# A change to a kernel

A Trainium2 kernel in Tile for eight cores. Each change is traced through the code before it is run; then its result is given, and at the end why.

## The inputs

From the reference program:

~~~python
D_MODEL = 1024
BATCH = 1
SEQ = 512
DEPTH = 2
HEAD_DIM = 64
BLOCK = 128
A_HEADS = 8
A_KV_HEADS = 2
WINDOW = 128
B_HEADS = 8
FOX_BIAS_INIT = 3.0
C_HEADS = 8
IDX_HEADS = 4
IDX_DIM = 64
DSA_TOPK_MAX = 256
D_HEADS = 8
MLA_Q_RANK = 256
MLA_KV_RANK = 128
MLA_NOPE = 64
MLA_ROPE = 32
MLA_V = 64
ROPE_THETA = 10000.0
N_EXPERTS = 16
N_GROUPS = 4
EXPERTS_PER_GROUP = N_EXPERTS // N_GROUPS
TOPK_GROUPS = 1
TOPK_EXPERTS = 2
D_FF_EXPERT = 512
LN_EPS = 1e-5
RMS_EPS = 1e-6
ALPHA = (2 * DEPTH) ** 0.25
BETA = (8 * DEPTH) ** -0.25
N_EVEN = (DEPTH + 1) // 2
N_ODD = DEPTH // 2
MIX_WIDTH = A_HEADS * HEAD_DIM + B_HEADS * HEAD_DIM
EVEN_SIZES = (A_HEADS * HEAD_DIM, A_KV_HEADS * HEAD_DIM, A_KV_HEADS * HEAD_DIM,
              B_HEADS * HEAD_DIM, B_HEADS * HEAD_DIM, B_HEADS * HEAD_DIM, B_HEADS)
EVEN_VALUE_SLOTS = (2, 5)
ODD_VALUE_SLOTS = (2,)
kernel_name = 'hybrid_swa_fox_dsa_mla_grouped_moe_deepnorm'
_drawn_inputs = setup_float32
def setup_float32(seed: int = 0) -> dict:
    key = jax.random.key(0)
    ks = jax.random.split(key, 20)
    nrm = lambda k, shape, scale: jax.random.normal(k, shape, jnp.float32) * scale
    even_in, odd_in = sum(EVEN_SIZES), sum(ODD_SIZES)
    ukv_scale = jnp.tile(jnp.concatenate([jnp.ones((MLA_NOPE,), jnp.float32),
                                          jnp.full((MLA_V,), BETA, jnp.float32)]), D_HEADS)
    return {
        'x': nrm(ks[0], (BATCH, SEQ, D_MODEL), 1.0),
        'even_w_in': nrm(ks[1], (N_EVEN, D_MODEL, even_in), D_MODEL ** -0.5) * _col_scale(EVEN_SIZES, EVEN_VALUE_SLOTS),
        'even_b_f': FOX_BIAS_INIT + nrm(ks[2], (N_EVEN, B_HEADS), 0.1),
        'even_sinks': nrm(ks[3], (N_EVEN, A_HEADS), 1.0),
        'odd_w_in': nrm(ks[4], (N_ODD, D_MODEL, odd_in), D_MODEL ** -0.5) * _col_scale(ODD_SIZES, ODD_VALUE_SLOTS),
        'odd_q_norm': 1.0 + nrm(ks[5], (N_ODD, MLA_Q_RANK), 0.02),
        'odd_kv_norm': 1.0 + nrm(ks[6], (N_ODD, MLA_KV_RANK), 0.02),
        'odd_w_uq': nrm(ks[7], (N_ODD, MLA_Q_RANK, D_HEADS * (MLA_NOPE + MLA_ROPE)), MLA_Q_RANK ** -0.5),
        'odd_w_ukv': nrm(ks[8], (N_ODD, MLA_KV_RANK, D_HEADS * (MLA_NOPE + MLA_V)), MLA_KV_RANK ** -0.5) * ukv_scale,
        'w_o': nrm(ks[9], (DEPTH, MIX_WIDTH, D_MODEL), MIX_WIDTH ** -0.5 * BETA),
        'ln_g': 1.0 + nrm(ks[10], (DEPTH, 2, D_MODEL), 0.02),
        'ln_b': nrm(ks[11], (DEPTH, 2, D_MODEL), 0.02),
        'router_w': nrm(ks[12], (D_MODEL, N_EXPERTS), D_MODEL ** -0.5),
        'router_b': nrm(ks[13], (N_EXPERTS,), 0.01),
        'moe_w_gate': nrm(ks[14], (DEPTH, N_EXPERTS, D_MODEL, D_FF_EXPERT), D_MODEL ** -0.5),
        'moe_w_up': nrm(ks[15], (DEPTH, N_EXPERTS, D_MODEL, D_FF_EXPERT), D_MODEL ** -0.5 * BETA),
        'moe_w_down': nrm(ks[16], (DEPTH, N_EXPERTS, D_FF_EXPERT, D_MODEL), D_FF_EXPERT ** -0.5 * BETA),
    }
def setup_float32(seed=0):
    import zlib
    import numpy as np
    out = dict(_drawn_inputs(seed))
    spreads = {}
    factors = {'even_b_f': 56.952,
     'even_sinks': 5.367,
     'odd_q_norm': 8.0,
     'odd_kv_norm': 8.0,
     'odd_w_uq': 2.9}
    for name, (base, spread) in spreads.items():
        noise = np.random.default_rng([zlib.crc32(name.encode()), seed]).standard_normal(out[name].shape)
        drawn = base * np.exp(spread * noise) if base else spread * noise
        out[name] = jnp.asarray(drawn.astype(out[name].dtype))
    for name, factor in factors.items():
        out[name] = (out[name] * factor).astype(out[name].dtype)
    return out
def setup_inputs():
    return {k: jnp.asarray(v).astype(jnp.bfloat16) for k, v in setup_float32(0).items()}
~~~

## The kernel

This version passes the check below. Parts that the changes do not touch are left out, as marked.

~~~python
import contextlib
import numpy as np
import ml_dtypes
from concourse import mybir
import concourse.bass as bass
A = mybir.ActivationFunctionType
O = mybir.AluOpType
X = mybir.AxisListType.X
bf = mybir.dt.bfloat16
f32 = mybir.dt.float32
i32 = mybir.dt.int32
u32 = mybir.dt.uint32
BF = ml_dtypes.bfloat16
CAP = 104
ROWS = 32
THIRDS = (10881, 3627, 1209, 403, 135, 45, 15, 5, 2, 1)
NEG = -1e30
BIG = 2.0 ** 100
ALPHA = 4.0 ** 0.25
RG = [list(range(8))]
DBG = {}
def input_shard_spec():
    ax = ("core_a", "core_b", "hbm")
    return {
        "even_b_f": (None, ax),
        "even_sinks": (None, ax),
        "moe_w_gate": (None, ax, None, None),
        "moe_w_up": (None, ax, None, None),
        "moe_w_down": (None, ax, None, None),
    }
def _consts():
    c = {}
    p = np.arange(128)
    b = np.zeros((128, 1408), np.float32)
    b[:, 0:128] = np.eye(128)
    b[:, 128:256] = np.where(p[None, :] <= p[:, None], 0.0, NEG)
    b[:3, 256:384] = 1.0
    b[:64, 384:448] = np.eye(64)
    b[:64, 448:512] = np.eye(64)
    for j in range(4):
        b[:64, 512 + 128 * j:576 + 128 * j] = -BIG * np.eye(64)
        b[:64, 576 + 128 * j:640 + 128 * j] = -BIG * np.eye(64)
        for e in range(2):
            sl = 2.0 ** -(2 * j + e + 1)
            b[64:66, 512 + 128 * j + 64 * e:576 + 128 * j + 64 * e] = sl
    b[:64, 1024:1152] = np.tile((p[:64, None] < p[None, :64]), (1, 2))
    b[:64, 1152:1280] = 1.0
    b[:, 1280:1408] = p[None, :]
    c["cb"] = b.astype(BF)
    f = np.zeros((128, 640), np.float32)
    f[:, 0:128] = (p[:, None] <= p[None, :])
    f[:, 128:256] = 1.0
# ... lines 53 to 83 left out
    S = np.arange(512)
    mk = np.zeros((8, 128, 512), np.float32)
# ... lines 86 to 88 left out
        mk[r, 64] = S % 256
        mk[r, 65] = 256 * (S // 256)
# ... lines 91 to 97 left out
    for r in range(8):
        rp[r, :, 0:64] = np.tile(ct[:, 64 * r:64 * r + 64], (4, 1))
        rp[r, :, 64:128] = np.tile(st[:, 64 * r:64 * r + 64], (4, 1))
# ... lines 101 to 107 left out
def kernel(tc, ins, outs):
    nc = tc.nc
    V, S, G, PE, SP = nc.vector, nc.scalar, nc.gpsimd, nc.tensor, nc.sync
    out = outs[0]
    C = {k: nc.inline_tensor(np.ascontiguousarray(v), name="kc_" + k) for k, v in _consts().items()}
    pid = SP.partition_id()
    gpid = V.partition_id()
    with tc.sbuf_pool(name="sb", bufs=1) as sb:
# ... lines 116 to 118 left out
        def T(shape, dt, name, tag=None):
            return cur[0].tile(shape, dt, name=name, tag=tag or name)
        def G0(shape, dt, name, tag=None):
            return sb.tile(shape, dt, name=name, tag=tag or name)
        cnt = [0]
        def P(shape=(128, 512), dt=f32):
            cnt[0] += 1
            return pp[0].tile(list(shape), dt, name=f"ps{cnt[0]}", tag="bank")
        def dbg(name, ap):
            if name in DBG:
                SP.dma_start(out=DBG[name][:], in_=ap)
        def mm(o, l, r, s, e, **k):
            PE.matmul(o, l, r, start=s, stop=e, **k)
        evn = [0]
        def evac(o, i):
            evn[0] += 1
            if evn[0] % 2:
                V.tensor_copy(o, i)
            else:
                S.activation(o, i, A.Copy)
        def exch(dst, src, **kw):
            with tc.collective(replica_groups=RG, shared_outs=[dst], sems=1) as cc:
                (recv,) = cc.sems
                inc = cc.remote_dma_broadcast_einops(dst, src, remote_sem=recv, **kw)
                cc.wait_inc(recv, 16, acquire=[dst])
                return cc.last_trigger
        chain = []
        def dep(inst, on, sync=True):
            tc.add_manual_dep(inst.ins, on.ins.name, mybir.DependencyInfo(
                mybir.DependencyClass.Sync if sync else mybir.DependencyClass.NoSync, mybir.DependencyReason.DATA), reason="pace")
        def bulk(o, i, after=None):
            ins_ = SP.dma_start(out=o, in_=i)
            if len(chain) >= 3:
                dep(ins_, chain[-3])
            if after is not None:
                dep(ins_, after)
            chain.append(ins_)
            return ins_
        def exch2(pairs, **kw):
            with tc.collective(replica_groups=RG, shared_outs=[d for d, _ in pairs], sems=len(pairs)) as cc:
                for (d, s_), sem in zip(pairs, cc.sems):
                    cc.remote_dma_broadcast_einops(d, s_, remote_sem=sem, **kw)
                for (d, s_), sem in zip(pairs, cc.sems):
                    cc.wait_inc(sem, 16, acquire=[d])
                return cc.last_trigger
# ... lines 164 to 168 left out
        def warm(n, after=None):
            p = wt[0] or P()
            first = None
            for i in range(n):
                ins_ = PE.matmul(p[:], wz[:, 0:128], wz[:], start=i == 0, stop=i == n - 1)
                first = first or ins_
                if i == 0 and after is not None:
                    dep(ins_, after)
            return first
        mixR = T([128, 8, 64], bf, "mixR")
        pool0 = tc.sbuf_pool(name="sb0", bufs=1)
        p0 = pool0.__enter__()
        xs = p0.tile([128, 4, 1024], bf, name="xs")
        cb = T([128, 1408], bf, "cb")
        SP.dma_start(out=cb[:, 0:512], in_=C["cb"][:, 0:512])
        for j in range(4):
            SP.dma_start(out=xs[:, j, :], in_=ins["x"][0, 128 * j:128 * j + 128, :])
        wl0 = p0.tile([128, 8, 385], bf, name="wl0")
        def wsl(lo, off, n):
            SP.dma_start(out=wl0[:, :, lo:lo + n],
                         in_=ins["even_w_in"][0, :, bass.ds(off, n)].rearrange("(a p) f -> p a f", p=128))
        hk = pid // 4
# ... lines 191 to 195 left out
        bfc = p0.tile([128, 2], bf, name="bfc")
        SP.dma_start(out=bfc[:, 0:1], in_=ins["even_b_f"][0:1, 0:1].broadcast_to([128, 1]))
        SP.dma_start(out=bfc[:, 1:2], in_=ins["even_sinks"][0:1, 0:1].broadcast_to([128, 1]))
        cf = T([128, 640], f32, "cf")
        SP.dma_start(out=cf[:, 0:256], in_=C["cf"][:, 0:256])
        am = p0.tile([128, 256], bf, name="am")
        SP.dma_start(out=am[:], in_=C["am"][bass.ds(pid, 1), :, :].rearrange("a p f -> (a p) f"))
        wsl(256, hk * 64 + 640, 64)
        wsl(320, pid * 64 + 1792, 64)
        SP.dma_start(out=cf[:, 256:640], in_=C["cf"][:, 256:640])
        SP.dma_start(out=cb[:, 512:1408], in_=C["cb"][:, 512:1408])
        xo = T([128, 512], bf, "xo")
        for h in range(2):
            SP.dma_start(out=xo[64 * h:64 * h + 64, :], in_=ins["x"][0, bass.ds(pid * 64, 64), 512 * h:512 * h + 512])
        lng = T([128, 4, 512], bf, "lng")
        lnb = T([128, 4, 512], bf, "lnb")
        for h in range(2):
            sv = lambda a: a[:, :, 512 * h:512 * h + 512].rearrange("l i f -> (l i) f").unsqueeze(0).broadcast_to([64, 4, 512])
            SP.dma_start(out=lng[64 * h:64 * h + 64, :, :], in_=sv(ins["ln_g"]))
            SP.dma_start(out=lnb[64 * h:64 * h + 64, :, :], in_=sv(ins["ln_b"]))
        rw = T([128, 8, 16], bf, "rw")
        SP.dma_start(out=rw[:], in_=ins["router_w"][:, :].rearrange("(a p) e -> p a e", p=128))
        rb = T([128, 16], bf, "rb")
        SP.dma_start(out=rb[:], in_=ins["router_b"][:].unsqueeze(0).broadcast_to([128, 16]))
# ... lines 220 to 223 left out
        WG, WU, WD = [], [], []
        def moe_tiles(l):
            WG.append(T([128, 2, 8, 512], bf, f"wg{l}", tag="wg"))
            WU.append(T([128, 2, 8, 512], bf, f"wu{l}", tag="wu"))
            WD.append(T([128, 2, 4, 1024], bf, f"wd{l}", tag="wd"))
        def moe_pieces(l):
            wg, wu, wd = WG[l], WU[l], WD[l]
            out_ = []
            for e in range(2):
                for q in range(2):
                    out_.append((wg[:, e, 4 * q:4 * q + 4, :], ins["moe_w_gate"][l, e, 512 * q:512 * q + 512, :].rearrange("(a p) f -> p a f", p=128)))
                    out_.append((wu[:, e, 4 * q:4 * q + 4, :], ins["moe_w_up"][l, e, 512 * q:512 * q + 512, :].rearrange("(a p) f -> p a f", p=128)))
            for e in range(2):
                for q in range(2):
                    out_.append((wd[:, e, 2 * q:2 * q + 2, :], ins["moe_w_down"][l, e, 256 * q:256 * q + 256, :].rearrange("(a p) f -> p a f", p=128)))
            return out_
        moe_tiles(0)
        mp0 = moe_pieces(0)
        for o_, i_ in mp0[:2]:
# ... lines 243 to 246 left out
        idd = cb[:, 384:512]
        trid = cb[0:64, 1024:1152]
        onesd = cb[0:64, 1152:1280]
        iot = cb[:, 1280:1408]
        Uf = cf[:, 0:128]
        onesf = cf[:, 128:256]
        pairf = cf[:, 256:384]
        io16 = cf[:, 384:400]
        rsm = cf[:, 400:416]
        mhalf = cf[:, 416:417]
        idf = cf[:, 512:640]
        cur[0] = p0
        caug = T([128, 512], bf, "caug")
        G.memset(caug[:], 0.0)
        ebase = T([128, 4], f32, "ebase")
# ... lines 262 to 275 left out
        def proj(dst, lo, sc):
            p = P()
            for c in range(8):
                mm(p[:], wl0[:, c, lo:lo + 128], xT[:, c, :], c == 0, c == 7)
            S.activation(dst[:], p[:], A.Copy, scale=sc)
# ... lines 281 to 311 left out
        LA, LB = [], [None] * 4
# ... lines 313 to 324 left out
        BL = ((3, pb3, 0), (2, pb20, 0), (0, pb20, 384), (1, pb1, 0))
# ... lines 326 to 346 left out
        PRB = T([128, 1280], bf, "PRB")
        PRA = T([128, 4, 256], bf, "PRA")
        offB = {3: 0, 2: 512, 0: 896, 1: 1024}
        mixp = P()
        def expA(j):
            S.activation(PRA[:, j, 0:LA[j][1]], LA[j][0], A.Exp, bias=rmA[:, j:j + 1], accum_out=rsA[:, j:j + 1])
        def expB(j):
            S.activation(PRB[:, offB[j]:offB[j] + LB[j][1]], LB[j][0], A.Exp, bias=rmB[:, j:j + 1], accum_out=rsB[:, j:j + 1])
# ... lines 355 to 387 left out
        def av(hd, j, t, L):
            lo = 64 * hd
            nb = L[1] // 128
            for b in range(nb):
                mm(mixp[lo:lo + 64, 128 * j:128 * j + 128], vv[:, L[2] + b, lo:lo + 64], t[:, 128 * b:128 * b + 128], b == 0, b == nb - 1, skip_group_check=True)
# ... lines 393 to 406 left out
        def oproj(chunks, wo):
            p = P()
            n = len(chunks)
            first = None
            for i, (lh, wc) in enumerate(chunks):
                for h in range(2):
                    ins_ = PE.matmul(p[64 * h:64 * h + 64, :], lh, wo[:, wc, 512 * h:512 * h + 512], start=i == 0, stop=i == n - 1)
                    first = first or ins_
            return p, first
# ... lines 416 to 440 left out
        def lnout(v, rstd, gi, dst):
            return V.scalar_tensor_tensor(dst, v, rstd, lnb[:, gi, :], O.mult, O.add)
        def tr32(src, name):
            pt = [P(), P()]
            for c in range(4):
                PE.transpose(pt[c // 2][:, 128 * (c % 2):128 * (c % 2) + 128], src[:, 128 * c:128 * c + 128], idf)
            return pt
# ... lines 448 to 454 left out
        def gain(l, on):
            cg_ = G0([128, 8, 2], f32, f"cgb{l}")
            gb_ = G0([128, 8, 2, 16], f32, f"gw{l}")
            for i_, src in enumerate((lng, lnb)):
                pt = P((128, 512), bf)
                for c in range(4):
                    ti = PE.transpose(pt[:, 128 * c:128 * c + 128], src[:, 2 * l, 128 * c:128 * c + 128], ident)
                    dep(ti, on[0], False)
                dep(S.activation(cg_[:, :, i_].rearrange("p (h c) -> p h c", h=2), pt[:].rearrange("p (c h t) -> p h c t", c=4, h=2)[:, :, :, 0], A.Copy), on[1], False)
            G.tensor_tensor(gb_[:], rwf[:].unsqueeze(2).broadcast_to([128, 8, 2, 16]), cg_[:].unsqueeze(3).broadcast_to([128, 8, 2, 16]), O.mult)
            gw.append(gb_)
        def gain_red(l):
            gsum = G0([128, 32], f32, f"gsum{l}")
            return gsum, V.reduce_sum(gsum[:], gw[l][:].rearrange("p k a b -> p (a b) k"), axis=X)
        def gain_sums(l, on, gsum):
            ps_ = P()
            dep(PE.matmul(ps_[:, 0:32], onesf, gsum[:], start=True, stop=True), on[0], False)
            sg_ = G0([128, 2, 16], f32, f"sgw{l}")
            si_ = S.activation(sg_[:].rearrange("p a b -> p (a b)"), ps_[:, 0:32], A.Copy)
            if on[1]:
                dep(si_, on[1], False)
            sgw.append(sg_)
# ... lines 477 to 480 left out
            def __init__(self, l):
                self.l = l
            def transposes(self, u, vi):
                self.pt = tr32(u, "r")
                self.xt = T([128, 4, 2, 64], f32, f"xrt{self.l}", tag="xrt")
                self.xfl = self.xt[:].rearrange("p c h t -> p (c h t)")
                V.tensor_copy(self.xfl[:, 0:256], self.pt[0][:, 0:256])
            def logits(self, sqi):
                dep(S.activation(self.xfl[:, 256:512], self.pt[1][:, 0:256], A.Copy), sqi, False)
                warm(1)
                self.lg = P()
                for i, k in enumerate((0, 4, 1, 5, 2, 6, 3, 7)):
                    for h in range(2):
                        mm(self.lg[64 * h:64 * h + 64, 0:16], self.xt[:, k % 4, k // 4, :], gw[self.l][:, k, 0, :], i == 0, i == 7)
            def finish(self, mean, rstd):
                l = self.l
                nz = T([128, 16], f32, f"nz{l}", tag="nz")
                V.scalar_tensor_tensor(nz[:], sgw[l][:, 0, :], mean, self.lg[:, 0:16], O.mult, O.subtract)
                V.scalar_tensor_tensor(nz[:], nz[:], rstd, sgw[l][:, 1, :], O.mult, O.subtract)
                return nz
        def moe(l, xb, nz, xb_out, later, xres, hook=None):
# ... lines 502 to 505 left out
            def t16(nm, w=16, dt=f32):
                return T([128, w], dt, nm + n, tag=nm)
# ... lines 508 to 559 left out
            MU = T([64, 192], bf, f"MU{l}", tag="MU")
# ... lines 561 to 574 left out
            def over(dense, sa, sx, g2h):
# ... lines 576 to 615 left out
                ST = T([128, 8, 64], bf, f"STo{l}", tag="ST")
# ... lines 617 to 643 left out
            EQ = T([64, 2, 16, 16], bf, f"EQ{l}", tag="EQ")
# ... lines 645 to 658 left out
            HT = []
            for e in range(2):
# ... lines 661 to 676 left out
                if e == 0:
# ... lines 678 to 685 left out
                    ST = T([128, 2, 2, 128], bf, f"ST{l}", tag="ST")
# ... lines 687 to 697 left out
            Y = [T([128, 1024], bf, f"y{l}{e}", tag=f"y{e}") for e in range(2)]
            part = T([128, 2, 1024], bf, f"part{l}", tag="part")
            rcv = T([128, 2, 2, 512], bf, f"rcv{l}", tag="rcvc")
            def down(e, h):
                py = P()
                for f in range(4):
                    mm(py[0:CAP, :], HT[e][:, f, :], wd[:, e, f, 512 * h:512 * h + 512], f == 0, f == 3)
                if e == 1:
                    V.tensor_scalar(Y[e][0:CAP, 512 * h:512 * h + 512], py[0:CAP, :], 0.5, None, O.mult)
                else:
                    S.activation(Y[e][0:CAP, 512 * h:512 * h + 512], py[0:CAP, :], A.Copy, scale=0.5)
            def comb(h):
                for b in range(2):
                    pr = P()
                    for e in range(2):
                        mm(pr[:], ST[0:CAP, e, b, :], Y[e][0:CAP, 512 * h:512 * h + 512], e == 0, e == 1)
                    if b == 0:
                        V.tensor_copy(part[:, b, 512 * h:512 * h + 512], pr[:])
                    else:
                        S.activation(part[:, b, 512 * h:512 * h + 512], pr[:], A.Copy)
# ... lines 718 to 745 left out
            for h in range(2):
                for b in range(2):
                    ins_ = PE.matmul(p[64 * h:64 * h + 64, :], Bm[:, b, :], rcv[:, h, b, :], start=b == 0, stop=b == 1)
                    fi = fi or ins_
            return p, fi
        cur[0] = sb
        pool0.__exit__(None, None, None)
        pool1 = tc.sbuf_pool(name="sb1", bufs=1, reuse_waits="tile")
        pool1_t = cur[0] = pool1.__enter__()
        w1 = T([128, 8, 1380], bf, "w1")
        wuq = T([128, 2, 768], bf, "wuq")
        wukv = T([128, 1024], bf, "wukv")
        mk = T([128, 512], bf, "mk")
        rp = T([128, 128], f32, "rp")
        gcb = T([128, 3], bf, "gcb")
        gcol = T([128, 3], f32, "gcol")
        rtk = T([64, 64], f32, "rtk")
        wrr = T([128, 2, 2, 8, 32], bf, "wrr")
        wukT = T([128, 4, 128], bf, "wukT")
        def load_e1(after):
            for o_, i_ in mp0[5:]:
                bulk(o_, i_, after)
            for k in range(3):
                load_w1(k)
        def load_w1(k, after=None):
            bulk(w1[:, 2 * k:2 * k + 2, :], ins["odd_w_in"][0, 256 * k:256 * k + 256, :].rearrange("(a p) f -> p a f", p=128), after)
        def load_l1(after):
# ... lines 773 to 775 left out
            small = []
            small.append(SP.dma_start(out=gcb[:, 0:1], in_=ins["odd_kv_norm"][0:1, :].rearrange("o p -> p o")))
            for a in range(2):
                small.append(SP.dma_start(out=gcb[:, 1 + a:2 + a], in_=ins["odd_q_norm"][0:1, 128 * a:128 * a + 128].rearrange("o p -> p o")))
            small.append(SP.dma_start(out=rtk[:], in_=C["rt"][bass.ds(pid, 1), :, :].rearrange("a p f -> (a p) f")))
            small.append(SP.dma_start(out=mk[:], in_=C["mk"][bass.ds(pid, 1), :, :].rearrange("a p f -> (a p) f")))
            small.append(SP.dma_start(out=rp[:], in_=C["rp"][bass.ds(pid, 1), :, :].rearrange("a p f -> (a p) f")))
            for s_ in small:
                dep(s_, after)
        def prep_l1(on):
            dep(S.activation(gcol[:], gcb[:], A.Copy), on[0], False)
            uqv = wuq[:].rearrange("p a (h x) -> p a h x", h=8)
            ukv = wukv[:].rearrange("p (h x) -> p h x", h=8)
            pt = P()
            for j in range(4):
                for e in range(2):
                    dep(PE.matmul(pt[64 * e:64 * e + 64, 128 * j:128 * j + 128], ukv[:, 2 * j + e, 0:64], ident, start=True, stop=True, skip_group_check=True), on[1], False)
            S.activation(wukT[:].rearrange("p a b -> p (a b)"), pt[:], A.Copy)
            for a in range(2):
                S.activation(wrr[:, a, 0, :, :], uqv[:, a, :, 64:96], A.Copy)
                S.activation(wrr[:, a, 1, :, 0:16], uqv[:, a, :, 80:96], A.Copy)
                S.activation(wrr[:, a, 1, :, 16:32], uqv[:, a, :, 64:80], A.Copy)
        cur[0] = sb
        p, fi = oproj([(mixR[:, r, :], r) for r in range(8)], wo0)
        for o_, i_ in mp0[2:5]:
            bulk(o_, i_, fi)
        gain_sums(0, (fi, None), gsum0)
        warm(2)
# ... lines 804 to 820 left out
        cp.__exit__(None, None, None)
        cw = tc.psum_pool(name="psW", bufs=1, reuse_waits="tile")
        psW = cw.__enter__()
        cx = tc.psum_pool(name="psX", bufs=1, reuse_waits="tile")
        psX = cx.__enter__()
        cl = tc.psum_pool(name="psL", bufs=4, reuse_waits="tile")
        psL = cl.__enter__()
        cg = tc.psum_pool(name="psG", bufs=2, reuse_waits="tile")
        pp[0] = cg.__enter__()
        wt[0] = psX.tile([128, 512], f32, name="wd", tag="wd")
        def L(nm):
            return psL.tile([128, 512], f32, name=nm, tag="lg")
        pt = [L("ptm0"), L("ptm1")]
# ... lines 834 to 840 left out
        def xk(k):
            return xt[:, k % 4, k // 4, :]
        def xkk(k):
            return (xt if k < 8 else xtl)[:, k % 4, (k % 8) // 4, :]
# ... lines 845 to 860 left out
        for h in range(4):
            for k in range(8):
                mm(pqi[64:128, 64 * h:64 * h + 64], w1[:, k, 640 + 64 * h:704 + 64 * h], xk(k), k == 0, k == 7, skip_group_check=True)
        for k in range(8):
            for h in range(2):
                mm(pqi[64 * h:64 * h + 64, 256:258], xk(k), w1[:, k, 960 + h:964:2], k == 0, k == 7, skip_group_check=True)
        qiT = T([128, 256], bf, "qiT")
        G.memset(qiT[0:64, :], 0.0)
        S.activation(qiT[64:128, :], pqi[64:128, 0:256], A.Copy)
        wi = T([128, 2], f32, "wi")
        mz = T([128, 512], bf, "mz")
        G.memset(mz[64:128, :], 0.0)
        wii = S.activation(wi[:], pqi[:, 256:258], A.Copy)
        for k in range(4):
            bulk(wo1[:, 2 * k:2 * k + 2, :], ins["w_o"][1, 256 * k:256 * k + 256, :].rearrange("(r p) n -> p r n", p=128), wii)
        dep(S.activation(mz[0:64, :], mk[0:64, :], A.Copy), wii, False)
        lmi = [None]
        def lat_mm(k):
            mm(pkq[0:64, 0:160], xkk(k), w1[:, k % 8, 1220:1380], k == 0, k == 15)
            lmi[0] = PE.matmul(pkq[64:128, 0:256], xkk(k), w1[:, k % 8, 964:1220], start=k == 0, stop=k == 15)
        for k in range(8):
            lat_mm(k)
        kAv = kvA[:].rearrange("p r a t -> p a r t")
        psc = [L("psc0"), L("psc1")]
        for q in range(2):
            mm(psc[q][:], qiT[:, 128 * q:128 * q + 128], kAv[:, 0, :, :], True, True)
        for k in range(8, 16):
            lat_mm(k)
        prep_l1((wii, lmi[0]))
        sct0 = G0([128, 512], f32, "sct0", tag="y0")
        sct1 = G0([128, 512], f32, "sct1", tag="y1")
        S.activation(sct0[:], psc[0][:], A.Relu)
        rl = S.activation(sct1[:], psc[1][:], A.Relu)
        s0i = V.scalar_tensor_tensor(sct0[:], sct0[:], wi[:, 0:1], mz[:], O.mult, O.add)
        V.scalar_tensor_tensor(sct0[:], sct1[:], wi[:, 1:2], sct0[:], O.mult, O.add)
        sco = T([64, 512], bf, "sco")
        V.tensor_tensor(sco[:], sct0[0:64, :], sct0[64:128, :], O.add)
        pq1 = L("pq1")
        for h in range(8):
            for k in range(8):
                mm(pq1[0:64, 64 * h:64 * h + 64], w1[:, k, 64 * h:64 * h + 64], xk(k), k == 0, k == 7, skip_group_check=True)
        sqj = T([128, 256], bf, "sqj")
        ss = T([128, 2], f32, "ss")
        dep(S.activation(sqj[0:64, 0:128], pkq[0:64, 0:128], A.Square, accum_out=ss[0:64, 0:1]), rl, False)
        S.activation(sqj[64:128, :], pkq[64:128, 0:256], A.Square, accum_out=ss[64:128, 0:1])
        krs = T([64, 2, 32], f32, "krs")
        S.activation(krs[:, 0, :], pkq[0:64, 128:160], A.Copy)
        S.activation(krs[:, 1, 0:16], pkq[0:64, 144:160], A.Copy)
        S.activation(krs[:, 1, 16:32], pkq[0:64, 128:144], A.Copy)
        ssi = V.tensor_scalar(ss[:, 1:2], ss[:, 0:1], cf[:, 490:491], cf[:, 491:492], O.mult, O.add)
        G.tensor_tensor(ss[:, 1:2], ss[:, 1:2], mhalf, O.pow)
        krf = T([64, 2, 32], f32, "krf")
        dep(ssi, s0i, False)
        G.tensor_tensor(krf[:].rearrange("p a b -> p (a b)"), krs[:].rearrange("p a b -> p (a b)"), rtk[:], O.mult)
        kn = T([64, 256], f32, "kn")
        G.tensor_tensor(kn[:, 128:256].rearrange("p (a b) -> p a b", a=4), krf[:, 0, :].unsqueeze(1).broadcast_to([64, 4, 32]),
                        krf[:, 1, :].unsqueeze(1).broadcast_to([64, 4, 32]), O.add)
        S.activation(kn[:, 0:128], pkq[0:64, 0:128], A.Copy, scale=ss[0:64, 1:2])
        ptk = P()
        warm(3, rl)
        for i in range(2):
            PE.transpose(ptk[:, 64 * i:64 * i + 64], kn[:, 128 * i:128 * i + 128], idf[0:64, 0:64])
# ... lines 923 to 926 left out
        kvl = V.tensor_tensor(kv2[:, 3, :], ptk[:, 64:128], kv2[:, 1, :], O.subtract)
# ... lines 928 to 940 left out
        qcT = T([128, 512], bf, "qcT")
# ... lines 942 to 947 left out
        pn_ = P()
        for j in range(4):
            i = 0
            for a in range(2):
                for hl in range(2):
                    for e in range(2):
                        h = 2 * j + e
                        mm(pn_[64 * e:64 * e + 64, 64 * j:64 * j + 64], wuq[:, a, 96 * h:96 * h + 64], cqh[:, hl, a, :], i == 0, i == 3, skip_group_check=True)
                    i += 1
        qnh = T([128, 2, 4, 64], bf, "qnh")
        qn0 = qnh[:, 0, :, :].rearrange("p a b -> p (a b)")
        S.activation(qn0, pn_[:, 0:256], A.Copy)
        V.tensor_tensor(qnh[:, 1, :, :].rearrange("p a b -> p (a b)"), pn_[:, 0:256], qn0, O.subtract)
        prp = psW.tile([128, 512], f32, name="prp", tag="pw")
        for j in range(4):
            for i in range(2):
                t_ = 0
                for a in range(2):
                    for hl in range(2):
                        for rep in range(2):
                            mm(prp[64 * rep:64 * rep + 64, 128 * j + 64 * i:128 * j + 64 * i + 64],
                               wrr[:, a, i, 2 * j:2 * j + 2, :].rearrange("p a b -> p (a b)"), cqh[:, hl, a, :], t_ == 0, t_ == 3, skip_group_check=True)
                        t_ += 1
        pa = [P(), P()]
        warm(2)
        for h in range(8):
            e, j = h % 2, h // 2
            for hl in range(2):
                mm(pa[e][:, 64 * j:64 * j + 64], wukT[64 * e:64 * e + 64, j, :], qnh[64 * e:64 * e + 64, hl, j, :], hl == 0, hl == 1)
        qabh = T([128, 4, 2, 64], bf, "qabh")
        qabl = T([128, 4, 2, 64], bf, "qabl")
        for e in range(2):
            pv = pa[e][:, 0:256].rearrange("p (j t) -> p j t", j=4)
            qai = S.activation(qabh[:, :, e, :], pv, A.Copy)
            V.tensor_tensor(qabl[:, :, e, :], pv, qabh[:, :, e, :], O.subtract)
        rt2 = G0([128, 4, 2, 64], f32, "rt2", tag="xrt")
        V.tensor_tensor(rt2[:].rearrange("p j a b -> p j (a b)"), prp[:].rearrange("p (j x) -> p j x", j=4), rp[:].unsqueeze(1).broadcast_to([128, 4, 128]), O.mult)
        qv = T([128, 4, 64], f32, "qv")
        G.tensor_tensor(qv[:], rt2[:, :, 0, :], rt2[:, :, 1, :], O.add)
        qvh = T([128, 4, 64], bf, "qvh")
        S.activation(qvh[64:128, :, :], qv[64:128, :, :], A.Copy)
        for e in range(2):
            S.activation(qrp[32 * e:32 * e + 32, :, e, :], qv[32 * e:32 * e + 32, :, :], A.Copy)
        G.tensor_tensor(qrp[64:96, :, 0, :], qv[64:96, :, :], qvh[64:96, :, :], O.subtract)
        V.tensor_tensor(qrp[96:128, :, 1, :], qv[96:128, :, :], qvh[96:128, :, :], O.subtract)
        warm(2, qai)
# ... lines 994 to 998 left out
        ckc = G.tensor_copy(ckt[:], kvB[:, :, 0, :])
        for o_, i_ in moe_pieces(1):
            bulk(o_, i_, ckc)
        mkc = T([128, 512], bf, "mkc")
        mke = T([64, 512], bf, "mke")
        G.tensor_copy(mkc[64:128, :], mk[64:128, :])
        mki = [None]
        def search():
            KK = 128.0
            cn = T([128, 16], f32, "cn")
            jk = T([128, 512], bf, "jk")
            V.tensor_scalar(jk[0:64, :], sco[:], 0.0, 0.0, O.is_ge, O.add, accum_out=cn[0:64, 0:1])
            V.tensor_scalar(cn[0:64, 1:2], cn[0:64, 0:1], KK, -0.5, O.is_ge, O.add)
            sf = T([128, 512], bf, "sf")
            for h in range(2):
                V.tensor_scalar(sf[64 * h:64 * h + 64, :], sco[:], cn[0:64, 1:2], None, O.mult)
                V.tensor_scalar(cn[64 * h:64 * h + 64, 2:3], cn[0:64, 1:2], KK - (513.0 - KK), (KK + 513.0 - KK) / 2, O.mult, O.add)
            cd = T([128, 1], i32, "cd")
            for h in range(2):
                G.memset(cd[64 * h:64 * h + 64, :], THIRDS[0] * 65536 * (h + 1))
            ad = T([128, 1], f32, "adbit")
            ge = T([128, 1], f32, "gebit")
            yield
            for i, b in enumerate(THIRDS):
                ci_ = V.tensor_scalar(jk[:], sf[:], cd[:].bitcast(f32), 0.0, O.is_ge, O.add, accum_out=cn[:, 3:4])
                V.tensor_scalar(ad[:], cd[:], cf[:, 495 + i:496 + i], None, O.add)
                while pend:
                    dep(ci_, pend.pop(), False)
                V.tensor_scalar(ge[:], cn[:, 3:4], cn[:, 2:3], float(b * 65536), O.is_ge, O.mult)
                for h in range(2):
                    V.scalar_tensor_tensor(cd[64 * h:64 * h + 64, :], ge[64 * h:64 * h + 64, :], ad[64 * h:64 * h + 64, :], ge[64 - 64 * h:128 - 64 * h, :], O.add, O.add)
                yield
            th = T([64, 1], f32, "thr")
            thi = V.tensor_scalar(th[:], cd[0:64, :].bitcast(f32), cn[0:64, 1:2], 4.0, O.mult, O.mult)
            yield thi
            gtm = T([64, 512], bf, "gtm")
            eqm = T([64, 512], bf, "eqm")
            V.tensor_scalar(mkc[0:64, :], sco[:], th[:], None, O.is_lt)
            V.tensor_scalar(eqm[:], sco[:], th[:], None, O.is_equal)
            csm = T([64, 512], bf, "csm")
            V.tensor_tensor_scan(csm[:], onesf[0:64, 0:1].broadcast_to([64, 512]), eqm[:], 0.0, O.mult, O.add)
            V.tensor_scalar(gtm[:], sco[:], th[:], 0.0, O.is_gt, O.add, accum_out=cn[0:64, 4:5])
            V.tensor_scalar(cn[0:64, 5:6], cn[0:64, 4:5], -1.0, KK, O.mult, O.add)
            mki[0] = V.scalar_tensor_tensor(mke[:], csm[:], cn[0:64, 5:6], eqm[:], O.is_gt, O.mult)
        PT = {"D": G0([128, 4, 4, 128], bf, "PTD", tag="Sl"), "C": G0([128, 4, 4, 128], bf, "PTC", tag="xg")}
        def sm_max(nm, p, pr):
            m = T([128, 4], f32, f"sm{nm}{pr}")
            mi = V.reduce_max(m[:, 1:2], p[:], axis=X, negate=True)
            if nm == "D":
                pend.append(mi)
            return m
        m_last = [None]
        def sm_exp(nm, p, m, pr):
            e = T([128, 512], bf, f"e{nm}{pr}", tag=f"e{pr}")
            m_last[0] = S.activation(e[:], p[:], A.Exp, bias=m[:, 1:2], accum_out=m[:, 2:3])
            return e
# ... lines 1055 to 1077 left out
        def mkD(p, pr):
            qh = qabh[:, pr, :, :].rearrange("p a b -> p (a b)")
            mm(p[:], qh, kBv[:, 0, :, :], False, False)
            mm(p[:], qh, kBv[:, 2, :, :], False, False)
        def mkD2(p, pr):
            ql = qabl[:, pr, :, :].rearrange("p a b -> p (a b)")
            qr = qrp[:, pr, :, :].rearrange("p a b -> p (a b)")
            mm(p[:], ql, kBv[:, 0, :, :], False, False)
            mm(p[:], qr, kBv[:, 1, :, :], False, False)
            return PE.matmul(p[:], qr, kBv[:, 3, :, :], start=False, stop=True)
        def mkC(p, pr):
            mm(p[:], idd, mk[:], True, False)
            mm(p[:], qcT[:, 128 * pr:128 * pr + 128], kAv[:, 0, :, :], False, False)
        def mkC2(p, pr):
            return PE.matmul(p[:], cb[:, 512 + 128 * pr:640 + 128 * pr], mkc[:], start=False, stop=False)
        def mkC3(p, pr):
            return PE.matmul(p[:], cb[0:64, 512:640], mke[:], start=False, stop=True)
        ukv = wukv[:].rearrange("p (h x) -> p h x", h=8)
        LD = [L(f"LD{i}") for i in range(4)]
        for pr in range(4):
            mm(LD[pr][:], idd, mk[:], True, False)
        pend = [kvl, loi]
        thi = None
        sg = search()
        for _ in range(5):
            next(sg)
        for pr in range(4):
            mkD(LD[pr], pr)
        for pr in range(4):
# ... lines 1107 to 1112 left out
        LC, em_ = [], []
        for pr in range(4):
# ... lines 1115 to 1123 left out
        for v_ in sg:
            thi = v_ or thi
        po = P()
        for b in range(4):
            poi = PE.matmul(po[:], cks[:, b, :], PT["D"][:, b, :, :].rearrange("p a b -> p (a b)"), start=b == 0, stop=b == 3)
        for pr in range(4):
            c2i = mkC2(LC[pr], pr)
            dep(c2i, poi, False)
        gsum1, gri = gain_red(1)
        dep(gri, mki[0], False)
        olT = T([128, 8, 64], bf, "olT")
        S.activation(olT[:].rearrange("p a b -> p (a b)"), po[:], A.Copy)
        pd = P()
        for h in range(8):
            e = h % 2
            pdi = PE.matmul(pd[64 * e:64 * e + 64, 64 * (h // 2):64 * (h // 2) + 64], ukv[:, h, 64:128], olT[:, h, :], start=True, stop=True, skip_group_check=True)
            dep(pdi, c2i, False)
        oD = T([128, 4, 64], bf, "oD")
        S.activation(oD[:].rearrange("p a b -> p (a b)"), pd[:, 0:256], A.Copy)
        oC = T([128, 4, 64], bf, "oC")
        pw = psW.tile([128, 512], f32, name="pw", tag="pw")
        pwi = [pdi]
        def opD(i):
            for h in range(2):
                w_ = PE.matmul(pw[64 * h:64 * h + 64, :], oD[:, i, :], wo1[:, 4 + i, 512 * h:512 * h + 512], start=i == 0, stop=False, skip_group_check=True)
                dep(w_, pwi[0], False)
                pwi[0] = w_
        opD(0)
        opD(1)
        for pr in range(4):
            c3i = mkC3(LC[pr], pr)
            dep(c3i, pwi[0], False)
        pwi[0] = c3i
        opD(2)
        opD(3)
        em_ = []
        for pr in range(4):
            m = sm_max("C", LC[pr], pr)
            em_.append((sm_exp("C", LC[pr], m, pr), m))
        exi = m_last[0]
        po = L("poC")
        def avC(pr):
            for b in range(4):
                for e in range(2):
                    mm(po[64 * e:64 * e + 64, 64 * pr:64 * pr + 64], vcs[:, b, :], PT["C"][:, b, pr, 64 * e:64 * e + 64], b == 0, b == 3, skip_group_check=True)
            V.tensor_copy(oC[:, pr, :], po[:, 64 * pr:64 * pr + 64])
        def opC(pr):
            for h in range(2):
                dep(PE.matmul(pw[64 * h:64 * h + 64, :], oC[:, pr, :], wo1[:, pr, 512 * h:512 * h + 512], start=False, stop=pr == 3, skip_group_check=True), pwi[0], False)
        for pr in range(4):
# ... lines 1174 to 1195 left out
        wt[0] = None
        cp = tc.psum_pool(name="ps2", bufs=8, reuse_waits="tile")
        pp[0] = cp.__enter__()
        p, fi = moe(1, x3, nz, lambda: lnout(v2[:], rstd2, 2, x3[:]), lambda: lnout(v2[:], rstd2, 2, x3f[:]), x3f[:])
# ... lines 1200 to 1211 left out
~~~

## The check

Each version is built for the chip and then run in the instruction-level simulator with its race detector on. The run must end, and the outputs must be finite and agree with the reference within bounds. A version can fail by a data race, a semaphore race, a deadlock, NaN or inf, wrong values, a read of memory that it has not written, or a refusal by the build. The simulator fills memory that was never written with NaN and refuses most reads of bytes that still belong to an earlier tile. Tile gives a tile its slot at its first write; tiles of one tag take their slots in the order in which the code first writes them, while other ready work may be reordered; a deadlock over slots is found when the kernel is built.

## Change 1, to the kernel above

~~~diff
--- before.py
+++ after.py
@@ -31,21 +31,22 @@
 def _consts():
     c = {}
     p = np.arange(128)
-    b = np.zeros((128, 1408), np.float32)
+    b = np.zeros((128, 1664), np.float32)
     b[:, 0:128] = np.eye(128)
     b[:, 128:256] = np.where(p[None, :] <= p[:, None], 0.0, NEG)
     b[:3, 256:384] = 1.0
     b[:64, 384:448] = np.eye(64)
     b[:64, 448:512] = np.eye(64)
     for j in range(4):
-        b[:64, 512 + 128 * j:576 + 128 * j] = -BIG * np.eye(64)
-        b[:64, 576 + 128 * j:640 + 128 * j] = -BIG * np.eye(64)
+        b[:64, 512 + 128 * j:640 + 128 * j] = np.tile(np.eye(64), (1, 2))
         for e in range(2):
             sl = 2.0 ** -(2 * j + e + 1)
             b[64:66, 512 + 128 * j + 64 * e:576 + 128 * j + 64 * e] = sl
     b[:64, 1024:1152] = np.tile((p[:64, None] < p[None, :64]), (1, 2))
     b[:64, 1152:1280] = 1.0
     b[:, 1280:1408] = p[None, :]
+    b[:, 1408:1536] = -BIG * np.tile(np.eye(64), (2, 2))
+    b[:, 1536:1664] = -np.eye(128)
     c["cb"] = b.astype(BF)
     f = np.zeros((128, 640), np.float32)
     f[:, 0:128] = (p[:, None] <= p[None, :])
@@ -179,7 +180,7 @@
         pool0 = tc.sbuf_pool(name="sb0", bufs=1)
         p0 = pool0.__enter__()
         xs = p0.tile([128, 4, 1024], bf, name="xs")
-        cb = T([128, 1408], bf, "cb")
+        cb = T([128, 1664], bf, "cb")
         SP.dma_start(out=cb[:, 0:512], in_=C["cb"][:, 0:512])
         for j in range(4):
             SP.dma_start(out=xs[:, j, :], in_=ins["x"][0, 128 * j:128 * j + 128, :])
@@ -203,7 +204,7 @@
         wsl(256, hk * 64 + 640, 64)
         wsl(320, pid * 64 + 1792, 64)
         SP.dma_start(out=cf[:, 256:640], in_=C["cf"][:, 256:640])
-        SP.dma_start(out=cb[:, 512:1408], in_=C["cb"][:, 512:1408])
+        SP.dma_start(out=cb[:, 512:1664], in_=C["cb"][:, 512:1664])
         xo = T([128, 512], bf, "xo")
         for h in range(2):
             SP.dma_start(out=xo[64 * h:64 * h + 64, :], in_=ins["x"][0, bass.ds(pid * 64, 64), 512 * h:512 * h + 512])
@@ -255,6 +256,7 @@
         rsm = cf[:, 400:416]
         mhalf = cf[:, 416:417]
         idf = cf[:, 512:640]
+        negi = cb[:, 1536:1664]
         cur[0] = p0
         caug = T([128, 512], bf, "caug")
         G.memset(caug[:], 0.0)
@@ -757,6 +759,8 @@
         wukv = T([128, 1024], bf, "wukv")
         mk = T([128, 512], bf, "mk")
         rp = T([128, 128], f32, "rp")
+        mz = T([128, 512], bf, "mz")
+        G.memset(mz[64:128, :], 0.0)
         gcb = T([128, 3], bf, "gcb")
         gcol = T([128, 3], f32, "gcol")
         rtk = T([64, 64], f32, "rtk")
@@ -782,6 +786,7 @@
             small.append(SP.dma_start(out=rp[:], in_=C["rp"][bass.ds(pid, 1), :, :].rearrange("a p f -> (a p) f")))
             for s_ in small:
                 dep(s_, after)
+        wuki = []
         def prep_l1(on):
             dep(S.activation(gcol[:], gcb[:], A.Copy), on[0], False)
             uqv = wuq[:].rearrange("p a (h x) -> p a h x", h=8)
@@ -790,7 +795,7 @@
             for j in range(4):
                 for e in range(2):
                     dep(PE.matmul(pt[64 * e:64 * e + 64, 128 * j:128 * j + 128], ukv[:, 2 * j + e, 0:64], ident, start=True, stop=True, skip_group_check=True), on[1], False)
-            S.activation(wukT[:].rearrange("p a b -> p (a b)"), pt[:], A.Copy)
+            wuki.append(S.activation(wukT[:].rearrange("p a b -> p (a b)"), pt[:], A.Copy))
             for a in range(2):
                 S.activation(wrr[:, a, 0, :, :], uqv[:, a, :, 64:96], A.Copy)
                 S.activation(wrr[:, a, 1, :, 0:16], uqv[:, a, :, 80:96], A.Copy)
@@ -868,8 +873,6 @@
         G.memset(qiT[0:64, :], 0.0)
         S.activation(qiT[64:128, :], pqi[64:128, 0:256], A.Copy)
         wi = T([128, 2], f32, "wi")
-        mz = T([128, 512], bf, "mz")
-        G.memset(mz[64:128, :], 0.0)
         wii = S.activation(wi[:], pqi[:, 256:258], A.Copy)
         for k in range(4):
             bulk(wo1[:, 2 * k:2 * k + 2, :], ins["w_o"][1, 256 * k:256 * k + 256, :].rearrange("(r p) n -> p r n", p=128), wii)
@@ -891,6 +894,7 @@
         sct1 = G0([128, 512], f32, "sct1", tag="y1")
         S.activation(sct0[:], psc[0][:], A.Relu)
         rl = S.activation(sct1[:], psc[1][:], A.Relu)
+        dep(wuki[0], rl, False)
         s0i = V.scalar_tensor_tensor(sct0[:], sct0[:], wi[:, 0:1], mz[:], O.mult, O.add)
         V.scalar_tensor_tensor(sct0[:], sct1[:], wi[:, 1:2], sct0[:], O.mult, O.add)
         sco = T([64, 512], bf, "sco")
@@ -908,10 +912,11 @@
         S.activation(krs[:, 1, 0:16], pkq[0:64, 144:160], A.Copy)
         S.activation(krs[:, 1, 16:32], pkq[0:64, 128:144], A.Copy)
         ssi = V.tensor_scalar(ss[:, 1:2], ss[:, 0:1], cf[:, 490:491], cf[:, 491:492], O.mult, O.add)
-        G.tensor_tensor(ss[:, 1:2], ss[:, 1:2], mhalf, O.pow)
+        pwi_ = G.tensor_tensor(ss[:, 1:2], ss[:, 1:2], mhalf, O.pow)
         krf = T([64, 2, 32], f32, "krf")
         dep(ssi, s0i, False)
-        G.tensor_tensor(krf[:].rearrange("p a b -> p (a b)"), krs[:].rearrange("p a b -> p (a b)"), rtk[:], O.mult)
+        krfi = G.tensor_tensor(krf[:].rearrange("p a b -> p (a b)"), krs[:].rearrange("p a b -> p (a b)"), rtk[:], O.mult)
+        dep(krfi, pwi_, False)
         kn = T([64, 256], f32, "kn")
         G.tensor_tensor(kn[:, 128:256].rearrange("p (a b) -> p a b", a=4), krf[:, 0, :].unsqueeze(1).broadcast_to([64, 4, 32]),
                         krf[:, 1, :].unsqueeze(1).broadcast_to([64, 4, 32]), O.add)
@@ -957,7 +962,8 @@
         qnh = T([128, 2, 4, 64], bf, "qnh")
         qn0 = qnh[:, 0, :, :].rearrange("p a b -> p (a b)")
         S.activation(qn0, pn_[:, 0:256], A.Copy)
-        V.tensor_tensor(qnh[:, 1, :, :].rearrange("p a b -> p (a b)"), pn_[:, 0:256], qn0, O.subtract)
+        PE.matmul(pn_[:, 0:256], negi, qn0, start=False, stop=True, skip_group_check=True)
+        S.activation(qnh[:, 1, :, :].rearrange("p a b -> p (a b)"), pn_[:, 0:256], A.Copy)
         prp = psW.tile([128, 512], f32, name="prp", tag="pw")
         for j in range(4):
             for i in range(2):
@@ -979,7 +985,9 @@
         for e in range(2):
             pv = pa[e][:, 0:256].rearrange("p (j t) -> p j t", j=4)
             qai = S.activation(qabh[:, :, e, :], pv, A.Copy)
-            V.tensor_tensor(qabl[:, :, e, :], pv, qabh[:, :, e, :], O.subtract)
+        for e in range(2):
+            PE.matmul(pa[e][:, 0:256], negi, qabh[:, :, e, :], start=False, stop=True, skip_group_check=True)
+            S.activation(qabl[:, :, e, :], pa[e][:, 0:256].rearrange("p (j t) -> p j t", j=4), A.Copy)
         rt2 = G0([128, 4, 2, 64], f32, "rt2", tag="xrt")
         V.tensor_tensor(rt2[:].rearrange("p j a b -> p j (a b)"), prp[:].rearrange("p (j x) -> p j x", j=4), rp[:].unsqueeze(1).broadcast_to([128, 4, 128]), O.mult)
         qv = T([128, 4, 64], f32, "qv")
@@ -999,9 +1007,11 @@
         ckc = G.tensor_copy(ckt[:], kvB[:, :, 0, :])
         for o_, i_ in moe_pieces(1):
             bulk(o_, i_, ckc)
-        mkc = T([128, 512], bf, "mkc")
-        mke = T([64, 512], bf, "mke")
-        G.tensor_copy(mkc[64:128, :], mk[64:128, :])
+        ltm = T([128, 256], bf, "ltm")
+        mke = T([128, 256], bf, "mke")
+        sch = T([128, 256], bf, "sch")
+        for h in range(2):
+            dep(S.activation(sch[64 * h:64 * h + 64, :], sco[:, 256 * h:256 * h + 256], A.Copy), cqi, False)
         mki = [None]
         def search():
             KK = 128.0
@@ -1009,6 +1019,7 @@
             jk = T([128, 512], bf, "jk")
             V.tensor_scalar(jk[0:64, :], sco[:], 0.0, 0.0, O.is_ge, O.add, accum_out=cn[0:64, 0:1])
             V.tensor_scalar(cn[0:64, 1:2], cn[0:64, 0:1], KK, -0.5, O.is_ge, O.add)
+            S.activation(cn[64:128, 1:2], cn[0:64, 1:2], A.Copy)
             sf = T([128, 512], bf, "sf")
             for h in range(2):
                 V.tensor_scalar(sf[64 * h:64 * h + 64, :], sco[:], cn[0:64, 1:2], None, O.mult)
@@ -1028,18 +1039,19 @@
                 for h in range(2):
                     V.scalar_tensor_tensor(cd[64 * h:64 * h + 64, :], ge[64 * h:64 * h + 64, :], ad[64 * h:64 * h + 64, :], ge[64 - 64 * h:128 - 64 * h, :], O.add, O.add)
                 yield
-            th = T([64, 1], f32, "thr")
-            thi = V.tensor_scalar(th[:], cd[0:64, :].bitcast(f32), cn[0:64, 1:2], 4.0, O.mult, O.mult)
+            th = T([128, 1], f32, "thr")
+            thi = V.tensor_scalar(th[:], cd[:].bitcast(f32), cn[:, 1:2], 4.0, O.mult, O.mult)
             yield thi
-            gtm = T([64, 512], bf, "gtm")
-            eqm = T([64, 512], bf, "eqm")
-            V.tensor_scalar(mkc[0:64, :], sco[:], th[:], None, O.is_lt)
-            V.tensor_scalar(eqm[:], sco[:], th[:], None, O.is_equal)
-            csm = T([64, 512], bf, "csm")
-            V.tensor_tensor_scan(csm[:], onesf[0:64, 0:1].broadcast_to([64, 512]), eqm[:], 0.0, O.mult, O.add)
-            V.tensor_scalar(gtm[:], sco[:], th[:], 0.0, O.is_gt, O.add, accum_out=cn[0:64, 4:5])
-            V.tensor_scalar(cn[0:64, 5:6], cn[0:64, 4:5], -1.0, KK, O.mult, O.add)
-            mki[0] = V.scalar_tensor_tensor(mke[:], csm[:], cn[0:64, 5:6], eqm[:], O.is_gt, O.mult)
+            G.tensor_scalar(ltm[:], sch[:], th[:], None, O.is_lt)
+            gtm = T([128, 256], bf, "gtm")
+            eqm = T([128, 256], bf, "eqm")
+            V.tensor_scalar(eqm[:], sch[:], th[:], None, O.is_equal)
+            csm = T([128, 256], f32, "csm")
+            V.tensor_tensor_scan(csm[:], onesf[:, 0:1].broadcast_to([128, 256]), eqm[:], -KK, O.mult, O.add)
+            V.tensor_scalar(gtm[:], sch[:], th[:], 0.0, O.is_gt, O.add, accum_out=cn[:, 4:5])
+            V.scalar_tensor_tensor(cn[0:64, 5:6], cn[0:64, 4:5], -1.0, cn[64:128, 4:5], O.mult, O.subtract)
+            V.scalar_tensor_tensor(cn[64:128, 5:6], cn[0:64, 5:6], KK, csm[0:64, 255:256], O.subtract, O.subtract)
+            mki[0] = V.scalar_tensor_tensor(mke[:], csm[:], cn[:, 5:6], eqm[:], O.is_gt, O.mult)
         PT = {"D": G0([128, 4, 4, 128], bf, "PTD", tag="Sl"), "C": G0([128, 4, 4, 128], bf, "PTC", tag="xg")}
         def sm_max(nm, p, pr):
             m = T([128, 4], f32, f"sm{nm}{pr}")
@@ -1086,17 +1098,17 @@
             mm(p[:], qr, kBv[:, 1, :, :], False, False)
             return PE.matmul(p[:], qr, kBv[:, 3, :, :], start=False, stop=True)
         def mkC(p, pr):
-            mm(p[:], idd, mk[:], True, False)
+            mm(p[:], cb[:, 512 + 128 * pr:640 + 128 * pr], mk[:], True, False)
             mm(p[:], qcT[:, 128 * pr:128 * pr + 128], kAv[:, 0, :, :], False, False)
-        def mkC2(p, pr):
-            return PE.matmul(p[:], cb[:, 512 + 128 * pr:640 + 128 * pr], mkc[:], start=False, stop=False)
-        def mkC3(p, pr):
-            return PE.matmul(p[:], cb[0:64, 512:640], mke[:], start=False, stop=True)
+        def mkC2(p, msk, last):
+            for h in range(2):
+                i_ = PE.matmul(p[:, 256 * h:256 * h + 256], cb[64 * h:64 * h + 64, 1408:1536], msk[64 * h:64 * h + 64, :], start=False, stop=last, skip_group_check=True)
+            return i_
         ukv = wukv[:].rearrange("p (h x) -> p h x", h=8)
         LD = [L(f"LD{i}") for i in range(4)]
         for pr in range(4):
             mm(LD[pr][:], idd, mk[:], True, False)
-        pend = [kvl, loi]
+        pend = [kvl]
         thi = None
         sg = search()
         for _ in range(5):
@@ -1127,7 +1139,7 @@
         for b in range(4):
             poi = PE.matmul(po[:], cks[:, b, :], PT["D"][:, b, :, :].rearrange("p a b -> p (a b)"), start=b == 0, stop=b == 3)
         for pr in range(4):
-            c2i = mkC2(LC[pr], pr)
+            c2i = mkC2(LC[pr], ltm, False)
             dep(c2i, poi, False)
         gsum1, gri = gain_red(1)
         dep(gri, mki[0], False)
@@ -1151,7 +1163,7 @@
         opD(0)
         opD(1)
         for pr in range(4):
-            c3i = mkC3(LC[pr], pr)
+            c3i = mkC2(LC[pr], mke, True)
             dep(c3i, pwi[0], False)
         pwi[0] = c3i
         opD(2)
~~~

### Trace

**Step 1. Inventory, in diff order.**
- `_consts`: `b` grows from 1408 to 1664 columns. Columns 512:1024 rows 0:64 become identities, 1408:1536 holds -BIG identities on both halves, and 1536:1664 holds `-np.eye(128)`.
- `cb` tile and its second load widen to 1664. New view `negi`.
- `mz` tile and its memset move to pool1 setup.
- `wuki` list: the `wukT` copy gets a NoSync edge on `rl`. `krfi` gets one on `pwi_`.
- `qnh` low half: a DVE subtract becomes a PE matmul into `pn_` plus a ScalarE copy.
- `qabl`: the same replacement on `pa[0]` and `pa[1]`.
- `mkc` goes. `ltm`, `mke`, `sch`, `gtm`, `eqm`, `csm` become [128, 256]. `th` gets 128 rows.
- `search`: ScalarE copy into `cn[64:128, 1:2]`, split scan, a new formula for `cn` column 5.
- `mkC`, `mkC2`: the slope term moves into the first matmul, masks go by halves. `mkC3` goes.
- `pend` loses `loi`.

**Step 2. Constants and load.** `cb[:, 0:512]` and `cb[:, 512:1664]` together cover all 1664 columns, so `negi` and 1408:1536 are written before use. Growth is 256 × 2 = 512 bytes per partition. `mkc` frees 1024 bytes, `mke`, `gtm` and `eqm` shrink by 512 each, and `ltm` and `sch` add 512 each. Space is not a concern.

**Step 3. `mz` moved.** Is anything read unwritten? Rows 64:128 come from `G.memset(mz[64:128, :], 0.0)`, and rows 0:64 from the retained activation out of `mk[0:64, :]`. Both precede `s0i` as tracked dependencies.

**Step 4. New edges.** Can `dep(wuki[0], rl, False)` close a cycle? `rl` needs `psc[1]`, which needs `qiT` and `kAv`, not `wukT`. The `pt` of `prep_l1` keeps its psG slot until the copy, but the printed lines take no new `P()` between it and `rl`. The first one after is `ptk`, when `rl` is reachable. `pwi_` depends on `ss`, not on `krf`. No cycle.

**Step 5. `pn_`: what is in the bank before the negative matmul?** The filling loop is `for j in range(4)`, then a, hl, e, with `i == 0` as start and `i` raised after each `e` loop. At j=0, i=0, e=0 starts on partitions 0:64, columns 0:64, and e=1 on partitions 64:128. Steps i=1..3 accumulate. At j=1, i=0 starts again on columns 64:128. The Trainium skill's PSUM page states that a `first_mm` matmul clears the written bits over the whole 2 KiB bank in each quadrant it touches, leaving data in place. `pn_` is one [128, 512] f32 bank.

**Step 6. Bits by hand.**
- After j=0: columns 0:64 set.
- j=1 start: all clear in the quadrants, then 64:128 set.
- j=2: only 128:192 set.
- j=3: only 192:256 set, in both partition halves.

The data of columns 0:192 is still correct, so the ScalarE copy `S.activation(qn0, pn_[:, 0:256], A.Copy)` is right, as was the old DVE subtract. Reads by ScalarE do not alter the bits.

**Step 7. The added instruction.** `PE.matmul(pn_[:, 0:256], negi, qn0, start=False, stop=True, skip_group_check=True)` computes -qn0, since negi is symmetric. Could it still be an add in columns 0:192? With the bit clear a matmul without start overwrites. So columns 0:192 become -qn0, and only columns 192:256 become pn_ - qn0. `skip_group_check` silences a group check; it does not set bits. Ordering is sound: the matmul reads `qn0`, hence follows the copy, and the second copy follows the matmul.

**Step 8. Consequence.** `qnh[:, 1]` holds -qn0 for j=0..2. The `pa` loop adds hl=0 and hl=1 with the same `wukT` block, so `pa` for j=0..2 is W(qn0 - qn0) = 0. Six of eight heads lose their non-rope query, with finite numbers.

**Step 9. `pa[e]` has the same shape.** For h=0..7, j=h//2, start is `hl == 0` on columns 64j of all 128 partitions. After j=3 only columns 192:256 keep set bits. The later `negi` matmul overwrites 0:192 with -qabh, so the hi+lo pair cancels even if step 8 were absent.

**Step 10. Search halves.** `csm` starts from -KK. For the lower rows `cn5` = -(gt0 + gt1), so the test is cum > KK - gt. For the upper rows it is -gt - KK - (eq0 - KK) = -gt - eq0, so cum1 + eq0 > KK - gt. The tie rule is preserved. `th` on rows 64:128 needs `cd` to end equal in both halves. That rests on `cf[:, 495:505]`, whose lines are left out. `sch` rows h hold columns 256h of `sco`; `cn[64:128, 1:2]` is written by the ScalarE copy before `th` uses it. The STT with `cn` inputs at partitions 0 and 64 is the mixed-quadrant form; the Tile layer makes the later DVE instructions that can hang with it wait.

**Step 11. Engine legality.** `G.tensor_scalar(ltm...)` touches SBUF only. `qabl` and `qnh` copies are ScalarE reads of PSUM into SBUF.

**Step 12. C masks.** `mkC` starts the full bank once over 512 columns, so bits stay set for the half-column `start=False` matmuls, and the sums are right. `mkC2` uses rows 0:64 and then rows 64:128 as contraction, both into bank `p`. These are different row tiles in one bank, which the PSUM page warns collide on silicon and which Tile leaves in queue order. That is a possible bank conflict, dependent on overlap and on whether the simulator models it.

**Step 13. Weighing.** Steps 7 and 9 follow on every schedule from written-bit rules the simulator follows. Step 12 is possible rather than certain. D-branch queries for six heads become rope-only, with large-scaled query weights, so the error should far exceed tolerance. Expected: the run ends with finite but wrong outputs.

Verdict before the run: it gives wrong values (chance of passing: 6 in 100).

### Result

The version failed with a data race.

~~~text
concourse.bass_interp.WorkerRaceCondition: Worker process crashed during simulation: 1 (exit code 1), 2 (exit code 1), 3 (exit code 1), 4 (exit code 1), 5 (exit code 1), 6 (exit code 1), 7 (exit code 1), 8 (exit code 1)
Worker 1 raised bass_rust.PsumBankConflict: PSUM bank conflict (core 0): PE WRITE(LC0_1856) and the earlier PE WRITE(LC0_1856) both use PSUM bank 3, partitions 0-31, and nothing orders them: the earlier instruction is PE instruction #1761 and engine PE is only synchronized with PE instructions through #1743. PSUM collision: two Tensor Engine matmuls from different row tiles (stationary operands at SBUF partitions 0 and 64, tiling mode 64x128) write the same PSUM bank quadrant (partitions 0-127 and 0-127) without ordering. The PE array runs different row tiles of one tiling mode concurrently; o [cut]
Prior Instruction I-1964 :  PE Matmult wait:S[Pool_88]>=32 out=[dt.float32@LC0_1856_set:[[512, 128], [1, 256]]] in=[dt.bfloat16@ltm_1765_set:[[256, 64], [1, 256]], dt.bfloat16@cb_113_set+1408:[[1664, 64], [1, 128]]] start_tensor_calc=False stop_tensor_calc=False tile_size=(64, 128) tile_position=(0, 0) ldweights=False  layer=timed_kernel
Current Instruction I-1965 :  PE Matmult out=[dt.float32@LC0_1856_set+256:[[512, 128], [1, 256]]] in=[dt.bfloat16@ltm_1765_set+16384:[[256, 64], [1, 256]], dt.bfloat16@cb_113_set+107904:[[1664, 64], [1, 128]]] start_tensor_calc=False stop_tensor_calc=False tile_size=(64, 128) tile_position=(64, 0) ldweights=False  layer=timed_kernel
Prior Instruction Traceback:
File "kernel.py", line 1142, in kernel
c2i = mkC2(LC[pr], ltm, False)
File "kernel.py", line 1105, in mkC2
i_ = PE.matmul(p[:, 256 * h:256 * h + 256], cb[64 * h:64 * h + 64, 1408:1536], msk[64 * h:64 * h + 64, :], start=False, stop=last, skip_group_check=True)
F
~~~

## Why change 1 failed

Another version passed the same check. Against the failing version (the hunks that bear on the fault; 6 others are left out):

~~~diff
--- before.py
+++ after.py
@@ -45,8 +45,9 @@
     b[:64, 1024:1152] = np.tile((p[:64, None] < p[None, :64]), (1, 2))
     b[:64, 1152:1280] = 1.0
     b[:, 1280:1408] = p[None, :]
-    b[:, 1408:1536] = -BIG * np.tile(np.eye(64), (2, 2))
-    b[:, 1536:1664] = -np.eye(128)
+    for h in range(2):
+        b[64 * h:64 * h + 64, 1408 + 128 * h:1536 + 128 * h] = -BIG * np.tile(np.eye(64), (1, 2))
+    b[:, 1664:1792] = -np.eye(128)
     c["cb"] = b.astype(BF)
     f = np.zeros((128, 640), np.float32)
     f[:, 0:128] = (p[:, None] <= p[None, :])
@@ -962,8 +963,7 @@
         qnh = T([128, 2, 4, 64], bf, "qnh")
         qn0 = qnh[:, 0, :, :].rearrange("p a b -> p (a b)")
         S.activation(qn0, pn_[:, 0:256], A.Copy)
-        PE.matmul(pn_[:, 0:256], negi, qn0, start=False, stop=True, skip_group_check=True)
-        S.activation(qnh[:, 1, :, :].rearrange("p a b -> p (a b)"), pn_[:, 0:256], A.Copy)
+        V.tensor_tensor(qnh[:, 1, :, :].rearrange("p a b -> p (a b)"), pn_[:, 0:256], qn0, O.subtract)
         prp = psW.tile([128, 512], f32, name="prp", tag="pw")
         for j in range(4):
             for i in range(2):
@@ -986,8 +986,7 @@
             pv = pa[e][:, 0:256].rearrange("p (j t) -> p j t", j=4)
             qai = S.activation(qabh[:, :, e, :], pv, A.Copy)
         for e in range(2):
-            PE.matmul(pa[e][:, 0:256], negi, qabh[:, :, e, :], start=False, stop=True, skip_group_check=True)
-            S.activation(qabl[:, :, e, :], pa[e][:, 0:256].rearrange("p (j t) -> p j t", j=4), A.Copy)
+            V.tensor_tensor(qabl[:, :, e, :], pa[e][:, 0:256].rearrange("p (j t) -> p j t", j=4), qabh[:, :, e, :], O.subtract)
         rt2 = G0([128, 4, 2, 64], f32, "rt2", tag="xrt")
         V.tensor_tensor(rt2[:].rearrange("p j a b -> p j (a b)"), prp[:].rearrange("p (j x) -> p j x", j=4), rp[:].unsqueeze(1).broadcast_to([128, 4, 128]), O.mult)
         qv = T([128, 4, 64], f32, "qv")
@@ -1099,10 +1098,10 @@
             return PE.matmul(p[:], qr, kBv[:, 3, :, :], start=False, stop=True)
         def mkC(p, pr):
             mm(p[:], cb[:, 512 + 128 * pr:640 + 128 * pr], mk[:], True, False)
-            mm(p[:], qcT[:, 128 * pr:128 * pr + 128], kAv[:, 0, :, :], False, False)
-        def mkC2(p, msk, last):
+            mm(p[:], qcT[:, 128 * pr:128 * pr + 128], kAv[:, 0, :, :], False, True)
+        def mkC2(p, msk):
             for h in range(2):
-                i_ = PE.matmul(p[:, 256 * h:256 * h + 256], cb[64 * h:64 * h + 64, 1408:1536], msk[64 * h:64 * h + 64, :], start=False, stop=last, skip_group_check=True)
+                i_ = PE.matmul(p[:, 256 * h:256 * h + 256], cb[:, 1408 + 128 * h:1536 + 128 * h], msk[:], start=False, stop=True, skip_group_check=True)
             return i_
         ukv = wukv[:].rearrange("p (h x) -> p h x", h=8)
         LD = [L(f"LD{i}") for i in range(4)]
~~~

The rule is stated in the message and in the Trainium skill's PSUM page: two TensorE writes from different row tiles of one tiling mode into one bank and quadrant need explicit ordering.

In `mkC2`, `cb[64 * h:64 * h + 64, 1408:1536]` starts at partition 0 for h=0 and 64 for h=1. With 64 contraction rows these become `tile_position=(0, 0)` and `(64, 0)`. Their outputs, `p[:, 0:256]` and `p[:, 256:512]` in f32, are the two halves of one 2 KiB bank on all 128 partitions. The first call, for `LC0` with `ltm`, issues I-1964 and then I-1965. Nothing makes I-1965 wait, and disjoint columns do not help.

The repair splits the constant into two column blocks over zeros and passes `cb[:, 1408 + 128 * h:1536 + 128 * h]` with `msk[:]`. Both matmuls then contract over all 128 rows, so no second row tile exists. Zero weights remove the other half's mask. This is a cure.

In the passing kernel `mkC2` uses 128 rows and `mkC3` only rows 0:64, so only row tile 0. Its `pa` loop does use both row tiles, but `pa[0]` and `pa[1]` are separate banks.

A chip shows this fault too: the same page measured error 1004 for such writes at four or more fp32 columns, and here there are 256.

The trace in hindsight. Step 12 named the real pair but called it only "a possible bank conflict", and step 13 closed it as "possible rather than certain" and ranked it below the values. Step 12 left open "whether the simulator models it", although the check runs with the race detector on and fails a version for a data race. The printed loop settles it: adjacent matmuls in one `for h`, no `dep` between them, the same `p`, start partitions 0 and 64. The ordering is absent on every schedule. The race also stops the run before outputs are compared, so it is met first, and step 13's expectation that the run ends with finite but wrong outputs was false.

Steps 5 to 9 appear sound by the PSUM page: the last `start` leaves only columns 192:256 set, so the `negi` matmuls would overwrite 0:192. That was not run to a comparison. The passing version lacks this fault: both `negi` matmuls are replaced by `V.tensor_tensor(..., O.subtract)`.

To carry over. When a matmul is split over operand partitions 0:64 and 64:128, check whether both pieces write the same PSUM bank and quadrants. Without ordering between them, treat it as a certain conflict, even with disjoint columns.
